# Transformer layer mixing attention, convolution and linear recurrence, with squared-ReLU feed-forward

A Trainium2 kernel in Tile, and a series of changes to it. Each change is traced through the code, then its result is given.

The kernel handles 2048 tokens in two halves: `inproj` normalises and projects, three mixers (windowed attention, convolution, linear recurrence) run as the generator `mixers(h)`, and `outproj`, `up` and `down` finish each half. Matmul operands are split into a rounded high part and a remainder, many of them in the tiles `X(i)`, and `up` and `down` combine seven block products each. `tick` takes one generator step at a time between main matmuls, so mixer work fills gaps on the engines. Mixer results pass through DRAM scratch: `oscr` holds attention outputs, `wscr` their weights over the three patterns, and `mscr` the convolution and recurrence channels. Tile orders conflicting accesses as the code writes them, and the tags `M`, `W` and those of the PSUM banks hand out slots that are released after a tile's last reader.

## The inputs

The reference program's inputs, by name, type and shape:

~~~text
x: float32 [1, 2048, 1024]
norm1_g: float32 [1, 1024]
w_in: float32 [1, 1024, 2432]
conv_dw_w: float32 [1, 31, 256]
conv_dw_b: float32 [1, 256]
conv_ln_g: float32 [1, 256]
conv_ln_b: float32 [1, 256]
lru_conv_w: float32 [1, 4, 384]
lru_conv_b: float32 [1, 384]
lru_wa: float32 [1, 6, 64, 64]
lru_ba: float32 [1, 384]
lru_wx: float32 [1, 6, 64, 64]
lru_bx: float32 [1, 384]
lru_lambda: float32 [1, 384]
w_out: float32 [1, 1024, 1024]
norm2_g: float32 [1, 1024]
w_up: float32 [1, 1024, 4096]
w_down: float32 [1, 4096, 1024]
final_g: float32 [1024]
~~~

## The kernel

This version passes the check below. Parts that the changes do not touch are left out, as marked.

~~~python
import numpy as np
import concourse.bass as bass
import concourse.tile as tile
from concourse import mybir
F32 = mybir.dt.float32
F32R = mybir.dt.float32r
AF = mybir.ActivationFunctionType
OP = mybir.AluOpType
PSUM = bass.MemoryType.PSUM
P = 128
D = 1024
S = 2048
HS = 1024
NB = 512
KT = D // P
F = 4096
HD = 64
KH = KT // 2
TCKW = {"schedule_with_timeline_sim": False}
FT = F // P
NSET = FT // 2
MEAN = 256.0 / D
RMS_EPS = 1e-6
LN_EPS = 1e-5
TAPS = 31
LTAPS = 4
PATTERNS = ((128, 1), (512, 4), (2048, 16))
MASK = -1.0e30
LOW = -10_000_000
Q_T, K_T, V_T, CA_T, CG_T, LG_T, LX_T = 0, 3, 6, 9, 11, 13, 16
MIX_ORDER = [3, 4, 5, 6, 7, 0, 1, 2]
COLUMN_ORDER = ([11, 9, 12, 10, 0, 3, -1, 1, 4, 2, 5, 16, 13, 17, 14, 18, 15],
                [11, 9, 12, 10, 0, 3, 1, 4, 2, 5, 16, 13, 17, -1, 14, 18, 15])
VW = 3 * P
A11, A12, A22, S1, S2, S3, S4, A21 = range(8)
OUT_SHARE, UP_SHARE, DOWN_SHARE = 0.7, 1.0, 1.0
T_AT = ((2, 3), (16, 17), (8, 9), (10, 11), (12, 13), (14, 15))
S_AT = ((0, 1), (4, 5), (6, 7), (18, 19), (20, 21), (22, 23))
PRODUCTS = (1, 2, 7, 6, 4, 5, 3)
MOVING = {1: A11, 2: A12, 7: S3, 6: S2, 4: A22, 5: S1, 3: S4}
VEC = {}
# ... lines 42 to 47 left out
VEC_N = _n
CONST_N = 6 * 256 + P
# ... lines 50 to 70 left out
def body(tc, xt, w_in, w_v, w_out, w_up, w_down, vecs, lru_wa, lru_wx, consts, out):
    nc = tc.nc
    pools = {}
    def pool(name, bufs, space=None, **kw):
        if space is not None:
            kw["space"] = space
        cm = tc.tile_pool(name=name, bufs=bufs, **kw)
        pools[name] = cm
        return cm.__enter__()
    def close(*names):
        for name in names:
            pools.pop(name).__exit__(None, None, None)
# ... lines 83 to 85 left out
    pool("edge", 1, side="right").tile([P, 8], F32, name="edge")
# ... lines 87 to 89 left out
    rounded = [(xa if i < 6 else xb).tile([P, 4 * HS], F32R, name=f"rounded{i}") for i in range(7)]
# ... lines 91 to 94 left out
    def X(i):
        return rounded[i // 4][:, i % 4 * HS:(i % 4 + 1) * HS]
    def ring(tiles):
        at = [0]
        def take():
            at[0] += 1
            return tiles[(at[0] - 1) % len(tiles)]
        return take
    slot = ring([X(i) for i in range(24)])
    wide_ring = ring([X(24 + i // 2)[:, i % 2 * NB:(i % 2 + 1) * NB] for i in range(8)])
    tmp_tile = ring([fp.tile([P, NB], F32, name=f"tmp{i}") for i in range(3)])
    raw_tile = ring([fp.tile([P, NB], F32, name=f"raw{i}") for i in range(5)])
    row_tile = ring([fp.tile([P, HS], F32, name=f"row{i}") for i in range(2)])
    def z_tile():
        return zp.tile([P, HS], F32, name="z", tag="Z")
    def wide_tile():
        return wp.tile([P, HS + 32], F32, name="wide", tag="W")
    def work(h):
        return wide_tile() if h == 0 else mtile()
    def mtile():
        return mp.tile([P, 544], F32, name="m", tag="M")
    def work_pair(h):
        if h == 0:
            t = wp.tile([P, HS + 32], F32R, name="wr", tag="W")
            return t[:, :NB], t[:, NB:HS]
        return tuple(mp.tile([P, 544], F32R, name="mr", tag="M")[:, :NB] for _ in range(2))
    def main_bank():
        return pm.tile([P, NB], F32, name="mm", tag="mm")
    def mix_bank():
        return px.tile([P, NB], F32, name="mb", tag="mb")
    def conv_bank():
        return pc.tile([P, NB], F32, name="cb", tag="cb")
    def low():
        return tc.high_priority(offset=LOW)
    def first():
        return tc.high_priority()
# ... lines 131 to 149 left out
    ident = cst.tile([P, P], F32, name="ident")
    ones_d = cst.tile([P, P], F32, name="ones_d")
    ones_cr = cst.tile([P, P], F32R, name="ones_cr")
    vec = cst.tile([P, VEC_N], F32, name="vec")
# ... lines 154 to 156 left out
    eps_r = cst.tile([P, 1], F32, name="eps_r")
    nc.gpsimd.memset(eps_r, RMS_EPS)
    eps_l = cst.tile([P, 1], F32, name="eps_l")
    nc.gpsimd.memset(eps_l, LN_EPS)
    rcol = [cst.tile([P, HS // P], F32, name=f"rcol{h}") for h in range(2)]
    splus = cst.tile([P, 16], F32, name="splus")
    stat = [cst.tile([P, 96], F32, name=f"stat{h}") for h in range(2)]
    ncol = [cst.tile([P, 48], F32, name=f"ncol{h}") for h in range(2)]
    def v(name, i=0, n=1):
        at = VEC[name][0] + i
        return vec[:, at:at + n]
    def setup():
# ... lines 169 to 179 left out
        zero = cst.tile([P, 32], F32, name="zero")
# ... lines 181 to 201 left out
        nc.vector.tensor_scalar(w[4], w[2], -8.0, None, op0=OP.mult)
    def split(raw, h, l, scale=None):
        if scale is None:
            nc.scalar.copy(h, raw)
            nc.vector.tensor_sub(l, raw, h.bitcast(F32))
        else:
            nc.scalar.activation(h, raw, AF.Copy, scale=scale)
            nc.vector.scalar_tensor_tensor(l, raw, scale, h.bitcast(F32), op0=OP.mult, op1=OP.subtract)
    def load_w(src):
        n = src.shape[-1]
        raw = raw_tile()[:, :n]
        nc.sync.dma_start(raw, src)
        h, l = wide_ring()[:, :n], wide_ring()[:, :n]
        split(raw, h, l)
        return h, l
# ... lines 217 to 229 left out
    def sum_squares(sq, k, blk, src):
        cols = slice(blk * NB, (blk + 1) * NB)
        if k == 0:
            nc.scalar.activation(sq[:, cols], src, AF.Square)
        else:
            t = tmp_tile()
            nc.scalar.activation(t, src, AF.Square)
            nc.vector.tensor_add(sq[:, cols], sq[:, cols], t)
    def total(bank, ones, pair):
        h, l = pair
        with first():
            nc.tensor.matmul(bank, ones, h, start=True, stop=False)
            nc.tensor.matmul(bank, ones, l, start=False, stop=True)
    def quarter_mean(bank, pair):
        nc.tensor.matmul(bank, ones_cr, pair[0], start=True, stop=False)
        nc.tensor.matmul(bank, ones_cr, pair[1], start=False, stop=True)
# ... lines 246 to 277 left out
    def inproj(h, after=None):
# ... lines 279 to 303 left out
        def norm():
            for blk in range(2):
                cols = slice(blk * NB, (blk + 1) * NB)
                pair = [X((8 if h else 16) + i)[:, cols] for i in range(2)]
                split(sq[:, cols], *pair)
                bank = main_bank() if h else (mix_bank, conv_bank)[blk]()
                quarter_mean(bank, pair)
                nc.scalar.activation(r1[:, cols], bank, AF.Sqrt, bias=eps_r, scale=MEAN)
                nc.vector.reciprocal(r1[:, cols], r1[:, cols])
# ... lines 313 to 353 left out
        def project_v():
# ... lines 355 to 358 left out
            nc.sync.dma_start(rows, rscr[tok].rearrange("(c p) -> c p", p=P))
            bank = (main_bank if h else conv_bank)()
            nc.tensor.transpose(bank[:, 0:HS // P], rows, ident[0:8, 0:8])
            nc.scalar.copy(rcol[h], bank[:, :HS // P])
            for c0 in range(0, HS // P, 4):
                banks = [main_bank()[:, :VW] for _ in range(4)]
                for k in range(KT):
                    wh, wl = load_w(w_v[k])
                    ah, al = acts[k]
                    for i, bank in enumerate(banks):
                        c = slice((c0 + i) * P, (c0 + i + 1) * P)
                        nc.tensor.matmul(bank, ah[:, c], wh, start=k == 0, stop=False)
                        nc.tensor.matmul(bank, ah[:, c], wl, start=False, stop=False)
# ... lines 372 to 379 left out
        for n, grp in enumerate(cols_):
            if grp[0] < 0:
                project_v()
                continue
            if after is not None:
                after(n)
            src = lambda t, q: w_in[t if t < V_T else t - 3][:, q * NB:(q + 1) * NB]
            if n == 0 and h == 0:
                project(src, grp, acts, KT, evac, (KT - 2, norm))
            elif n == 0:
                project(src, grp, acts, KT, lambda t, b_: held.append((t, b_)))
                norm()
                for t, b_ in held:
                    evac(t, b_)
            else:
                project(src, grp, acts, KT, evac)
    def loads(h):
        return nc.gpsimd if h else nc.sync
    def stores(h):
        return nc.gpsimd if h else nc.sync
    def conv_taps(t0, n, early, tiles=(0, 1)):
        tile_, q = wide_tile if early else mtile, nc.sync if early else nc.gpsimd
        us, ys = [], []
        for t in tiles:
            us.append(tile_())
            q.dma_start(us[-1][:, :n + 30], uscr[t][:, t0 + 2:t0 + n + 32])
            ys.append(tile_()[:, :n])
        yield 0
        yield 0
        for k in range(TAPS):
            for t, u, a in zip(tiles, us, ys):
                w = v("conv_dw_w", t * TAPS + k)
                if k == 0:
                    nc.vector.tensor_scalar(a, u[:, 0:n], w, v("conv_dw_b", t), op0=OP.mult, op1=OP.add)
                else:
                    nc.vector.scalar_tensor_tensor(a, u[:, k:k + n], w, a, op0=OP.mult, op1=OP.add)
            if len(tiles) == 2 or k % 2 == 0:
                yield 1.5
        return ys
    def conv_norm(t0, yc, early):
        tile_, q = wide_tile if early else mtile, nc.sync if early else nc.gpsimd
        s = tile_()[:, :NB]
        nc.vector.tensor_add(s, yc[0], yc[1])
        pair = work_pair(0 if early else 1)
        split(s, *pair)
        yield 1.4
        yield 0
        bank = conv_bank()
        total(bank, ones_cr, pair)
        yield 0
        for a in yc:
            nc.vector.tensor_sub(a, a, bank)
        q0 = tile_()[:, :NB]
        nc.scalar.activation(s, yc[0], AF.Square)
        nc.scalar.activation(q0, yc[1], AF.Square)
        yield 1.4
        nc.vector.tensor_add(q0, q0, s)
        pair = work_pair(0 if early else 1)
        split(q0, *pair)
        yield 1.4
        yield 0
        bank = conv_bank()
        total(bank, ones_cr, pair)
        yield 0
        nc.scalar.activation(s, bank, AF.Sqrt, bias=eps_l)
        nc.vector.reciprocal(s, s)
        yield 3.3
        for t, a in enumerate(yc):
            nc.vector.tensor_mul(a, a, s)
            nc.scalar.activation(a, a, AF.Silu, scale=v("conv_ln_g", t), bias=v("conv_ln_b", t))
        yield 1.4
        for t, a in enumerate(yc):
            q.dma_start(mscr[3 + t][:, t0:t0 + NB], a)
        yield 0
    def conv_whole(t0, n, early):
        ys = yield from conv_taps(t0, n, early)
        for c in range(0, n, NB):
            yield from conv_norm(t0 + c, [a[:, c:c + NB] for a in ys], early)
    def conv_ahead(t0):
        a, = yield from conv_taps(t0, HS, True, (0,))
        nc.sync.dma_start(cscr, a)
    def conv_rest(t0):
        for c in range(0, HS, NB):
            other = mtile()[:, :NB]
            nc.gpsimd.dma_start(other, cscr[:, c:c + NB])
            a, = yield from conv_taps(t0 + c, NB, False, (1,))
            yield from conv_norm(t0 + c, [other, a], False)
    state = cst.tile([P, 3], F32, name="state")
    def mtile_r():
        return mp.tile([P, 544], F32R, name="mr", tag="M")[:, :NB]
    def lru_mixer(h):
        n = HS if h == 0 else NB
        for t0 in range(h * HS, (h + 1) * HS, n):
            for t in range(3):
                x = work(h)
                gw = mtile_r()
                loads(h).dma_start(x[:, :n + 3], lscr[t][:, t0 + 29:t0 + n + 32])
                loads(h).dma_start(gw[:, :NB].bitcast(F32), gates_w[t])
                u = work(h)[:, :n]
                if h:
                    yield 0
                    yield 0
                nc.vector.tensor_scalar(u, x[:, 0:n], v("lru_conv_w", t * LTAPS), v("lru_conv_b", t), op0=OP.mult, op1=OP.add)
                for k in range(1, LTAPS):
                    if k == 2:
                        yield 1.3
                    nc.vector.scalar_tensor_tensor(u, x[:, k:k + n], v("lru_conv_w", t * LTAPS + k), u, op0=OP.mult, op1=OP.add)
                yield 1.5
                r, i = work(h)[:, :n], work(h)[:, :n]
                for c in range(0, n, NB):
                    uh, ul = work_pair(h)
                    split(u[:, c:c + NB], uh, ul)
                    yield 0.7
                    yield 0
                    for m, (dst, name) in enumerate(((r, "lru_ba"), (i, "lru_bx"))):
                        bank = mix_bank() if h and m else conv_bank()
                        wh, wl = (gw[:, part * P:(part + 1) * P] for part in (m, 2 + m))
                        with first():
                            nc.tensor.matmul(bank, wh, uh, start=True, stop=False)
                            nc.tensor.matmul(bank, wh, ul, start=False, stop=False)
                            nc.tensor.matmul(bank, wl, uh, start=False, stop=True)
                        nc.scalar.activation(dst[:, c:c + NB], bank, AF.Sigmoid, bias=v(name, t))
                    yield 0
                nc.vector.tensor_mul(u, u, i)
                gg = work(h)[:, :n]
                loads(h).dma_start(gg, gscr[t][:, t0:t0 + n])
                a = work(h)[:, :n]
                nc.scalar.activation(a, r, AF.Exp, scale=splus[:, 12 + t:13 + t])
                nc.scalar.activation(r, r, AF.Tanh, scale=splus[:, 9 + t:10 + t])
                yield 0.7
                nc.scalar.activation(i, a, AF.Square)
                nc.vector.scalar_tensor_tensor(r, i, 1.0, r, op0=OP.add, op1=OP.mult)
                nc.scalar.activation(r, r, AF.Sqrt)
                yield 0.7
                nc.vector.tensor_mul(u, u, r)
                init = 0.0 if t0 == 0 else state[:, t:t + 1]
                nc.vector.tensor_tensor_scan(i, a, u, init, OP.mult, OP.add)
                if t0 + n < S:
                    nc.vector.tensor_copy(state[:, t:t + 1], i[:, n - 1:n])
                yield 2.1
                nc.vector.tensor_mul(gg, gg, i)
                yield 0.7
                stores(h).dma_start(mscr[5 + t][:, t0:t0 + n], gg)
    def attn_loads(h):
        return nc.gpsimd
    def fetch_keys(h, g, bt, half):
        load = attn_loads(h).dma_start
        c0 = h * HS + bt * NB + half * 256
        back = (P, NB, HS)[g]
        own = slice(c0, c0 + 256)
        lead = 0 if c0 < back else P if g == 0 else 256
        width = lead + 256
        raw = mtile()[:, :NB]
        for a in range(2):
            ap = slice(a * HD, (a + 1) * HD)
            load(raw[ap, :].rearrange("p (j n) -> p j n", j=2), zscr[Q_T + g][:, own].rearrange("(j p) n -> p j n", j=2))
        lows = []
        for j in range(2 if lead else 1):
            kl = mtile_r()[:, :width if lead else NB]
            lows.append(kl)
            rows = slice(j * HD, (j + 1) * HD)
            for a in range(2):
                dst = kl[a * HD:(a + 1) * HD, :].bitcast(F32)
                if g == 0 and lead:
                    load(dst, zscr[K_T + g][rows, c0 - lead:c0 + 256])
                elif lead:
# ... lines 546 to 548 left out
                else:
                    load(dst.rearrange("p (j n) -> p j n", j=2), zscr[K_T + g][:, own].rearrange("(j p) n -> p j n", j=2))
        vv = mtile()[:, :width]
        vc = slice(g * P, (g + 1) * P)
        if g == 0:
            load(vv.rearrange("p (b c) -> p b c", c=P), vscr[c0 - lead:c0 + 256, vc].rearrange("(b p) c -> p b c", p=P))
        else:
            for at, t in ((lead, 0),) + (((0, back),) if lead else ()):
# ... lines 557 to 561 left out
                else:
# ... lines 563 to 565 left out
                    for e in range(2):
                        load(dst[e * HD:(e + 1) * HD], src[:, at_r:at_r + 2, e, :])
        return raw, lows, vv, lead
    def split_keys(raw, lows, vv, lead):
        qs = mtile_r()
        nc.scalar.copy(qs, raw)
        nc.vector.tensor_sub(qs[HD:, :], raw[HD:, :], qs[HD:, :].bitcast(F32))
        keys = []
        for kl in lows:
# ... lines 575 to 579 left out
    def attention(h):
        sets = [(g, bt, half) for g in range(3) for bt in range(2) for half in range(2)]
        t0 = h * HS
        def bias_of(g):
            b = mtile()[:, :NB]
            attn_loads(h).dma_start(b, consts[:, g * NB:(g + 1) * NB])
            return b
# ... lines 587 to 613 left out
        def run_done():
            if done:
                for f in done.pop(0):
                    f()
        for n, (g, bt, half) in enumerate(sets):
            for uu in range(2):
# ... lines 620 to 637 left out
                for j in range(2):
# ... lines 639 to 647 left out
                    nc.vector.tensor_tensor_reduce(
                        sb[:, j * 256 + lo:j * 256 + 256], src, bias[:, j * 256 + lo:(j + 1) * 256],
                        1.0, -3.0e38, OP.add, OP.max, top[:, j:j + 1])
                nc.vector.tensor_scalar(neg, top, -1.0, None, op0=OP.mult)
                yield 1.2
                if pending is not None:
                    pending()
                    pending = None
                for j in range(2):
                    pj = sb[:, j * 256 + lo:j * 256 + 256]
                    nc.scalar.activation(pj, pj, AF.Exp, bias=neg[:, j:j + 1], accum_out=tot[:, j:j + 1])
                if uu == 0 and n + 1 < len(sets):
                    got = fetch_keys(h, *sets[n + 1])
                if uu and half and bt and g < 2:
                    bias = bias_of(g + 1)
                run_done()
                def turned(g=g, bt=bt, u=u, sl=sl, prev=prev, before=before, own=own, ob=ob, sb=sb, vv=vv):
                    pt = mix_bank()
                    with first():
                        for i in range(4):
                            if i % 2 or prev:
                                nc.tensor.transpose(pt[:, i * P:(i + 1) * P], sb[:, i * P:(i + 1) * P], ident)
                    ps = mtile()[:, :NB]
                    if prev:
                        nc.scalar.copy(ps, pt)
# ... lines 673 to 675 left out
                    def values():
                        for j in range(2):
                            hp = slice(j * HD, (j + 1) * HD)
                            with first():
                                if prev:
                                    c = slice(before + j * HD, before + (j + 1) * HD)
                                    nc.tensor.matmul(ob[hp, sl], vv[:, c], ps[:, j * 256:j * 256 + P], start=True, stop=False)
                                c = slice(own + j * HD, own + (j + 1) * HD)
                                nc.tensor.matmul(ob[hp, sl], vv[:, c], ps[:, j * 256 + P:j * 256 + 256], start=not prev, stop=True)
                        if u == 3:
                            batch_end(g, bt, ob)
                    return values
                turn = turned
                if uu and n + 1 < len(sets):
                    qs, keys, vv, lead = split_keys(*got)
                    yield 1.8
# ... lines 692 to 700 left out
    def store_stats(h, g):
        st = stat[h][:, 32 * g:32 * (g + 1)]
        dst = sscr[g][h * HS:(h + 1) * HS]
        if g == 0:
            stores(h).dma_start(dst.rearrange("(u p) f -> p u f", p=P), st.rearrange("p (u f) -> p u f", f=4))
        elif g == 1:
            stores(h).dma_start(dst.rearrange("(b s r) f -> s b r f", b=2, r=4), st.rearrange("p (b r f) -> p b r f", b=2, r=4))
        else:
            for e in range(2):
                stores(h).dma_start(dst.rearrange("(s u e) f -> e s u f", u=8, e=2)[e],
                                    st[e * HD:(e + 1) * HD].rearrange("p (u f) -> p u f", f=4))
    def combine(h):
        t0 = h * HS
        ml = mtile()
        both = ml[:, 128:320].rearrange("p (g w f) -> p g w f", g=3, f=4)
        m = ml[:, 0:48].rearrange("p (g w) -> p g w", g=3)
        l = ml[:, 48:96].rearrange("p (g w) -> p g w", g=3)
        top, tot = ml[:, 96:112], ml[:, 112:128]
        for j in range(2):
            for g in range(3):
                loads(h).dma_start(both[j * HD:(j + 1) * HD, g], sscr[g][t0:t0 + HS].rearrange("(c w) f -> c w f", w=16))
        yield 0
        yield 0
        yield 0
        for j in range(2):
            jp = slice(j * HD, (j + 1) * HD)
            nc.vector.tensor_copy(m[jp], both[jp, :, :, j])
            nc.vector.tensor_copy(l[jp], both[jp, :, :, 2 + j])
        def wide(a):
            return a.unsqueeze(1).to_broadcast([P, 3, 16])
        nc.vector.tensor_max(top, m[:, 0, :], m[:, 1, :])
        nc.vector.tensor_max(top, top, m[:, 2, :])
        nc.vector.tensor_tensor(m, m, wide(top), OP.subtract)
        nc.scalar.activation(m, m, AF.Exp)
        yield 1.2
        nc.vector.tensor_tensor(l, l, m, OP.mult)
        nc.vector.tensor_add(tot, l[:, 0, :], l[:, 1, :])
        nc.vector.tensor_add(tot, tot, l[:, 2, :])
        nc.vector.reciprocal(tot, tot)
        nc.vector.tensor_tensor(m, m, wide(tot), OP.mult)
        yield 1.2
        for g in range(3):
            for j in range(2):
                stores(h).dma_start(wscr[g][j, t0:t0 + HS].rearrange("(c w) -> c w", w=16), m[j * HD:(j + 1) * HD, g, :])
        yield 0
    def mixers(h):
        yield from attention(h)
        yield from combine(h)
        if h:
            yield from conv_rest(HS)
        else:
            yield from conv_whole(0, HS, True)
        yield from lru_mixer(h)
    aside, chores, credit = [None], [], [0.0]
    def chore():
        if chores and next(chores[0], chores) is chores:
            chores.pop(0)
    mains, seen = {}, [0]
    held_engines = (mybir.EngineType.PE, mybir.EngineType.DVE, mybir.EngineType.Activation)
    def tick(share):
        chore()
        credit[0] = min(credit[0] + share, 2.0 * share)
        if aside[0] is None or credit[0] <= 0:
            return
        traced = nc.cur_bb.bb.instructions
        for i in traced[seen[0]:]:
            mains[i.engine] = i
        at = len(traced)
        cost = next(aside[0], None)
        for i in traced[at:]:
            if i.engine in held_engines and i.engine in mains:
                tc.add_manual_dep(i, mains[i.engine].name, mybir.DependencyInfo(
                    mybir.DependencyClass.NoSync, mybir.DependencyReason.DATA), reason="step")
        seen[0] = len(traced)
        if cost is None:
            aside[0] = None
        else:
            credit[0] -= cost
    def hi(i):
        return X(i)[:, :NB]
    def lo(i):
        return X(i)[:, NB:]
    def f32(a):
        return a.bitcast(F32)
    def halves(raw, h, l):
        nc.scalar.copy(h, raw)
        nc.vector.tensor_sub(l, raw, f32(h))
    OPS = {A11: (0, 1, 8, 9), S2: (2, 24, 10, 11), S3: (3, 25, 12, 13), S1: (4, 5, 14, 15), A12: (6, 26, 16, 17),
           S4: (7, 27, 18, 19), A22: (20, 21, 22, 23)}
    ACTS = (16, 8)
    CHANNELS = (0, 4, 1, 5, 2, 6, 3, 7)
    def out_at(n):
        return 1 - n // 4 % 2, n % 4 + n // 8 * 4
    shares = {}
    def share_load(h, m, n):
        t0 = h * HS + m * NB
        w = shares[m, n] = mtile()[:, :NB]
        for j in range(2):
            nc.gpsimd.dma_start(w[j * HD:(j + 1) * HD, :], wscr[MIX_ORDER[n]][j:j + 1, t0:t0 + NB].to_broadcast([HD, NB]))
    def act_load(h, m, n0, n1):
        i, t0 = ACTS[m] + n0, h * HS + m * NB
        k = MIX_ORDER[n0]
        if k < 3:
            for n in range(n0, n1):
                g = MIX_ORDER[n]
                nc.sync.dma_start(f32(lo(ACTS[m] + n)), oscr[g][:, t0:t0 + NB])
                if (m, n) not in shares:
                    share_load(h, m, n)
            return
        dst = rounded[i // 4].rearrange("p (s b n) -> p s b n", s=4, b=2)[:, i % 4:i % 4 + n1 - n0, 1, :]
        nc.sync.dma_start(f32(dst), mscr[k:k + n1 - n0, :, t0:t0 + NB].rearrange("k p n -> p k n"))
    def act_split(m, n):
        i = ACTS[m] + n
        x = f32(lo(i))
        if (m, n) in shares:
            w = shares.pop((m, n))
            nc.vector.tensor_mul(w, w, x)
            x = w
        halves(x, hi(i), lo(i))
    def out_pair(w, pairs):
        if w in (2, 3):
            return X(20 + 2 * w), X(21 + 2 * w)
        i = w % 4 * 2
        return pairs[i:i + 2]
    def out_load(w, pairs):
        nc.sync.dma_start(f32(out_pair(w, pairs)[1]), out_w[CHANNELS[w]])
    def out_split(w, pairs):
        wh, wl = out_pair(w, pairs)
        halves(f32(wl), wh, wl)
    def out_matmuls(n, pairs, banks, ks):
        m, w = out_at(n)
        wh, wl = out_pair(w, pairs)
        bank = banks[n % 4]
        b0 = ACTS[m]
        for k in ks:
            sl = slice(k * P, (k + 1) * P)
            nc.tensor.matmul(bank, wh[:, sl], hi(b0 + k), start=k == 0, stop=False)
            nc.tensor.matmul(bank, wh[:, sl], lo(b0 + k), start=False, stop=False)
            nc.tensor.matmul(bank, wl[:, sl], hi(b0 + k), start=False, stop=k == KT - 1)
    def out_first(pairs):
        out_load(0, pairs)
        out_load(1, pairs)
        for n0, n1 in ((0, 2), (2, 4), (4, 5), (5, 8)):
            act_load(0, 1, n0, n1)
        last_act = next(i for i in reversed(nc.cur_bb.bb.instructions) if i.engine == mybir.EngineType.Activation)
        with tc.issue_after(last_act):
            out_split(0, pairs)
            for n in range(KT):
                act_split(1, n)
    def out_second(h, pairs):
        if not h:
            out_load(2, pairs)
            out_load(3, pairs)
        for n0, n1 in ((0, 2), (2, 4), (4, 5), (5, 8)):
            act_load(h, 0, n0, n1)
    def low_tiles(h):
        lp = pool(f"low{h}", 1, side="right", reuse_waits="tile")
        wraw = lp.tile([P, 4 * NB], F32, name="wraw")
        more = [lp.tile([P, HS], F32R, name=f"pair{5 + i}") for i in range(3)]
        plain = lp.tile([P, 3 * NB], F32, name="low")
        rest = [lp.tile([P, NB], F32, name=f"low{i}") for i in range(13)]
        at = [wraw[:, i * NB:(i + 1) * NB] for i in range(4)] + [plain[:, i * NB:(i + 1) * NB] for i in range(3)] + rest
        return wraw, plain, at, more
    class Weights:
        def __init__(self, wraw, plain, at, pairs):
            self.wraw, self.plain, self.at, self.pairs = wraw, plain, at, pairs
        def load(self, f):
            at = self.at
            nc.sync.dma_start(at[2], w_up[f][:, 2 * NB:3 * NB])
            nc.sync.dma_start(at[0], w_up[f][:, 0:NB])
            nc.sync.dma_start(at[4 + f % 2 * 2], w_up[f][:, NB:2 * NB])
        def sums(self, f):
            at, b22 = self.at, self.at[4 + f % 2 * 2]
            nc.vector.tensor_sub(at[3], at[2], at[0])
            nc.vector.tensor_sub(at[2], b22, at[2])
            nc.vector.tensor_sub(at[1], b22, at[3])
        def first(self):
            halves(self.wraw[:, :HS], self.pairs[0], self.pairs[1])
        def second(self):
            halves(self.wraw[:, HS:], self.pairs[2], self.pairs[3])
        def load_plain(self, f):
            nc.sync.dma_start(self.at[5], w_up[f][:, 3 * NB:])
        def before_fourth(self):
            nc.vector.tensor_sub(self.at[7], self.at[5], self.at[1])
        def plain_(self, f):
            halves(self.plain[:, f % 2 * NB:f % 2 * NB + HS], self.pairs[4], self.pairs[5])
        def fourth(self):
            halves(self.at[7], self.pairs[6][:, :NB], self.pairs[6][:, NB:])
        def of(self, i, f):
            if i == 4:
                return self.pairs[6][:, :NB], self.pairs[6][:, NB:]
            n, c = {1: (0, 0), 6: (0, 1), 7: (2, 0), 5: (2, 1)}.get(i, (4, (i + f + 1) % 2))
            return [self.pairs[n + j][:, c * NB:(c + 1) * NB] for j in range(2)]
    def sp_order():
        queued, mark = [], [len(nc.cur_bb.bb.instructions)]
        def in_order():
            for i in nc.cur_bb.bb.instructions[mark[0]:]:
                if i.engine == mybir.EngineType.SP:
                    if queued:
                        tc.add_manual_dep(i, queued[-1].name, mybir.DependencyInfo(
                            mybir.DependencyClass.NoSync, mybir.DependencyReason.DATA), reason="queue")
                    queued.append(i)
            mark[0] = len(nc.cur_bb.bb.instructions)
        return in_order
    def outproj(h, wts, banks, begun):
        at, pairs = wts.at, wts.pairs
        e_at = [mtile()[:, :NB] for _ in range(4)] if h else at[16:19]
        es = len(e_at)
        sq, sqt = (at[12], at[14]), at[19]
        names = (A21, A22, S1, A11, A12)
        tiles = [dict(zip(names, [at[i] for i in where])) for where in (
            (0, 1, 2, 3, 4), (5, 6, 7, 13, 15), (11, 5, 9, 7, 13), (10, 8, 3, 15, 17))]
        def where(n):
            m, w = out_at(n)
            return m, CHANNELS[w], slice(h * HS + m * NB, h * HS + (m + 1) * NB)
        def residual(n):
            m, d, tok = where(n)
            nc.sync.dma_start(e_at[n % es], xt[d][:, tok])
# ... lines 919 to 985 left out
    def split_op(op, k, src):
        halves(src, hi(OPS[op][k]), lo(OPS[op][k]))
    def up(h, wts, banks, rest, prologue):
# ... lines 989 to 992 left out
        OF = {1: A11, 2: A12, 3: S4, 4: A22, 5: S1, 6: S2, 7: S3}
        def product(i, f, bank, fresh):
            wh, wl = wts.of(i, f)
            for k in range(KH):
                x = OPS[OF[i]][k]
                sl = slice(k * P, (k + 1) * P)
                kw = {} if fresh else {"skip_group_check": True}
                nc.tensor.matmul(bank, wh[:, sl], hi(x), start=fresh and k == 0, stop=False, **kw)
                nc.tensor.matmul(bank, wh[:, sl], lo(x), start=False, stop=False, **kw)
                nc.tensor.matmul(bank, wl[:, sl], hi(x), start=False, stop=k == KH - 1, **kw)
        def put(q, f, t):
            nc.sync.dma_start(fscr[h, q, f], t)
        def squared(t, src):
            with first():
                nc.scalar.activation(t, src, AF.Relu)
            nc.scalar.activation(t, t, AF.Square)
# ... lines 1009 to 1026 left out
            def extra(stage):
                if not f:
                    start_of(stage)
                elif last:
                    prologue(stage)
# ... lines 1032 to 1126 left out
        def t_tiles(t):
            return [X(i) for i in T_AT[t % 6]]
        def s_tiles(g):
            return [X(i) for i in S_AT[g % 6]]
        def two(a):
            return a.rearrange("p (k n) -> p k n", k=2)
        def s_load(g):
            n, kp = divmod(g, 8)
            nc.sync.dma_start(two(f32(s_tiles(g)[1])),
                              fscr[h, MOVING[PRODUCTS[n]], 2 * kp:2 * kp + 2].rearrange("k p n -> p k n"))
        def s_split(g):
            sh, sl = s_tiles(g)
            halves(f32(sl), sh, sl)
# ... lines 1140 to 1142 left out
            def block(dst, a, b):
                rows = slice(16 * a + 2 * kp, 16 * a + 2 * kp + 2)
                nc.sync.dma_start(two(dst), w_down[rows, :, b * NB:(b + 1) * NB].rearrange("k p n -> p k n"))
# ... lines 1146 to 1151 left out
        def t_sum(t):
            n, kp = divmod(t, 8)
            i = PRODUCTS[n]
            if i in (7, 5):
                nc.vector.tensor_sub(kept[kp], kept[kp], second[t % 3])
            elif i == 6:
                nc.vector.tensor_add(kept[kp], kept[kp], second[t % 3])
            elif i == 4:
                nc.vector.tensor_sub(kept[kp], second[t % 3], kept[kp])
        def t_split(t):
            n, kp = divmod(t, 8)
            th, tl = t_tiles(t)
            halves(f32(tl) if n == 0 else second[t % 3] if PRODUCTS[n] == 3 else kept[kp], th, tl)
# ... lines 1165 to 1191 left out
    def down(h, steps, banks, hooks):
        s_load, s_split, s_tiles, t_load, t_sum, t_split, t_tiles, kept, second = steps
        lp = pool(f"early{h}", 1, reuse_waits="tile")
        kept.extend(lp.tile([P, HS], F32, name=f"kept{i}") for i in range(8))
        u = lp.tile([P, 4 * NB], F32, name="u")
        rp = pool(f"late{h}", 1, side="right", reuse_waits="tile")
        z0, z1 = (rp.tile([P, 4 * NB], F32, name=f"z{i}") for i in range(2))
        mrow = rp.tile([P, HS], F32, name="mrow")
        sq = {m: rp.tile([P, NB], F32, name=f"sum{m}") for m in (1, 0)}
        tmps = [rp.tile([P, NB], F32, name=f"square{i}") for i in range(2)]
        vv = rp.tile([P, 4 * NB], F32, name="v")
        sp = pool(f"second{h}", 1, side="right", reuse_waits="tile")
        second.extend(sp.tile([P, HS], F32, name=f"second{i}") for i in range(3))
        def part(t, j):
            return t[:, j * NB:(j + 1) * NB]
        def tok(m):
            return slice(h * HS + m * NB, h * HS + (m + 1) * NB)
        def three(t):
            return t.rearrange("p (j n) -> p j n", j=4)
        def res_load(z, m, dh):
            nc.sync.dma_start(three(z), xscr[4 * dh:4 * dh + 4, :, tok(m)].rearrange("j p n -> p j n"))
        def res_scale(z, m):
            nc.vector.tensor_mul(three(z), three(z), mrow[:, m * NB:(m + 1) * NB].unsqueeze(1).to_broadcast([P, 4, NB]))
        def squares(m, z, fresh):
            for j in range(4):
                if fresh and j == 0:
                    nc.scalar.activation(sq[m], part(z, j), AF.Square)
                else:
                    t = tmps[j % 2]
                    nc.scalar.activation(t, part(z, j), AF.Square)
                    nc.vector.tensor_add(sq[m], sq[m], t)
                if j % 2:
                    yield
# ... lines 1225 to 1286 left out
        def ahead(g):
            for name, to, do in (("s load", 6, s_load), ("s split", 3, s_split), ("sum", 4, t_sum), ("split", 3, t_split), ("load", 6, t_load)):
                while upto[name] < min(g + to, 56):
                    do(upto[name])
                    upto[name] += 1
# ... lines 1292 to 1302 left out
        def evac(i, j):
            if i == 1:
                nc.scalar.copy(part(u, j), banks[j])
            elif i == 7:
                nc.scalar.copy(part(vv, j), banks[j])
            elif i == 6:
                nc.vector.tensor_add(part(u, j), part(u, j), banks[j])
            else:
                z = {2: z0, 4: z1, 5: z0, 3: vv}[i]
                nc.vector.tensor_add(part(z, j), part(z, j), banks[j])
        def aside_of(n, kp):
            i = PRODUCTS[n]
            if i == 2:
# ... lines 1316 to 1318 left out
                elif kp == 3:
                    res_scale(z0, 0)
            elif i == 6 and kp == 0:
                res_load(z1, 1, 0)
            elif i == 4:
# ... lines 1324 to 1341 left out
        for g in range(56):
# ... lines 1343 to 1349 left out
            for x in range(8):
                j, kk = divmod(x, 2) if edge else (x % 4, x // 4)
                matmuls(g, j, kk)
                if kp == 7 and kk:
                    with first():
                        evac(i, j)
                if x in (3, 7) and (kp, x) not in ((7, 7), (0, 3)):
                    tick(DOWN_SHARE)
            if kp == 7:
                if i == 6:
                    nc.vector.tensor_add(vv, vv, u)
                elif i == 2:
                    chores.append(squares(0, z0, True))
                    nc.scalar.dma_start(yscr[:, :, tok(0)].rearrange("j p n -> p j n"), three(z0))
                elif i == 4:
                    chores.append(squares(1, z1, True))
                elif i == 5:
                    chores.append(finish(1, (z1, z0)))
            in_order()
        def again():
            nc.gpsimd.dma_start(three(z1), yscr[:, :, tok(0)].rearrange("j p n -> p j n"))
        return finish(0, (z1, vv), again)
    def run(gen):
        for _ in gen:
            pass
# ... lines 1375 to 1382 left out
    def left_pairs(h):
        bp = pool(f"pairs{h}", 1, reuse_waits="tile")
        return [bp.tile([P, HS], F32R, name=f"pair{i}") for i in range(5)]
    pairs = []
    def between(n):
        if n == 4:
            with tc.high_priority(offset=-1000):
                run(conv_ahead(HS))
        elif n == len(COLUMN_ORDER[1]) - 2:
            close("wide")
            pairs.extend(left_pairs(0))
            out_first(pairs)
# ... lines 1395 to 1397 left out
    next(aside[0])
    seen[0] = len(nc.cur_bb.bb.instructions)
    main = pool("banks", 1, PSUM, reuse_waits="tile")
    banks = [main.tile([P, NB], F32, name=f"bank{i}") for i in range(4)]
    begun = 0
    for h in range(2):
        wraw, plain, at, more = low_tiles(h)
        pairs = pairs + more
        wts = Weights(wraw, plain, at, pairs)
        rest = outproj(h, wts, banks, begun)
        steps = down_steps(h)
        up(h, wts, banks, rest, down_prologue(steps))
        close(f"low{h}", f"pairs{h}", f"xb{h}")
        state_ = {}
        def hooks(kp):
            if kp == 0:
                while aside[0] is not None:
                    tick(1e9)
            elif h == 0 and kp == 1:
                close("early0")
                nb = pool("xb1", 1, reuse_waits="tile")
                rounded[6] = nb.tile([P, 4 * HS], F32R, name="rounded7")
                state_["pairs"] = left_pairs(1)
                for n in range(5, 8):
                    share_load(1, 1, n)
            elif h == 0 and kp == 2:
                out_load(0, state_["pairs"])
            elif h == 0:
                for n0, n1 in ((), ((0, 2),), ((2, 4),), ((4, 5), (5, 6)), ((6, 8),), ())[kp - 2]:
                    act_load(1, 1, n0, n1)
                if kp in (3, 5, 6):
                    out_load({3: 1, 5: 2, 6: 3}[kp], state_["pairs"])
                if kp > 3:
                    act_split(1, 2 * kp - 8)
                    act_split(1, 2 * kp - 7)
                if kp == 5:
                    out_split(0, state_["pairs"])
        tail = down(h, steps, banks, hooks)
        close(f"second{h}")
        if h:
            while chores:
                chore()
            run(tail)
            close("early1", "late1")
        else:
            pairs = state_["pairs"]
            out_matmuls(0, pairs, banks, range(KT))
            out_second(1, pairs)
            while chores:
                chore()
            for _ in range(4):
# ... lines 1449 to 1457 left out
_LAUNCH = (("xt", (KT, P, S)), ("w_in", (16, P, KT * P)), ("w_v", (KT, P, VW)), ("w_out", (KT, P, KT * P)), ("w_up", (NSET, P, 4 * NB)),
           ("w_down", (FT, P, D)), ("vecs", (P, VEC_N)), ("lru_wa", (6, HD, HD)), ("lru_wx", (6, HD, HD)),
           ("consts", (P, CONST_N)))
def kernel(**inputs):
# ... lines 1462 to 1464 left out
    def lhs(w, m):
        return w.reshape(KT, P, m, P).transpose(2, 1, 0, 3).reshape(m, P, KT * P)
    def chan(x):
        return x.reshape(-1, x.shape[-1] // P, P).transpose(2, 1, 0).reshape(P, -1)
    arrays = {
        "xt": a["x"][0].T.reshape(KT, P, S),
        "w_in": lhs(np.concatenate([a["w_in"][0][:, :V_T * P], a["w_in"][0][:, CA_T * P:]], axis=1), 16),
        "w_v": a["w_in"][0][:, V_T * P:CA_T * P].reshape(KT, P, VW),
        "w_out": lhs(a["w_out"][0].reshape(KT, P, D)[MIX_ORDER].reshape(D, D), KT),
        "w_up": lhs(a["w_up"][0], FT).reshape(2, NSET, P, 2, NB)[[0, 1, 1, 0], :, :, [0, 1, 0, 1]].transpose(1, 2, 0, 3).reshape(NSET, P, 4 * NB),
        "w_down": a["w_down"][0].reshape(FT, P, D),
# ... lines 1476 to 1482 left out
    args = [nc.dram_tensor(f"in_{n}", shape, F32, kind="ExternalInput").ap() for n, shape in _LAUNCH]
    out = nc.dram_tensor("out", (KT, P, S), F32, kind="ExternalOutput").ap()
# ... lines 1485 to 1490 left out
~~~

## The check

Each version is built for the chip and then run in the instruction-level simulator with its race detector on. The run must end, and the outputs must be finite and agree with the reference within bounds. A version can fail by a data race (a PSUM bank conflict among them), a semaphore race, a deadlock, NaN or inf, wrong values, a read of memory that it has not written, or a refusal by the build. The simulator fills memory that was never written with NaN and refuses most reads of bytes that still belong to an earlier tile. Tile gives a tile its slot at its first write; tiles of one tag take their slots in the order in which the code first writes them, while other ready work may be reordered; a deadlock over slots is found when the kernel is built.

## Change 1, to the kernel above

~~~diff
--- before.py
+++ after.py
@@ -1423,7 +1423,7 @@
             elif h == 0 and kp == 2:
                 out_load(0, state_["pairs"])
             elif h == 0:
-                for n0, n1 in ((), ((0, 2),), ((2, 4),), ((4, 5), (5, 6)), ((6, 8),), ())[kp - 2]:
+                for n0, n1 in ((), ((0, 2),), ((2, 4), (5, 6)), ((4, 5), (6, 8)), (), ())[kp - 2]:
                     act_load(1, 1, n0, n1)
                 if kp in (3, 5, 6):
                     out_load({3: 1, 5: 2, 6: 3}[kp], state_["pairs"])
~~~

The change regroups the `act_load(1, 1, …)` calls in `hooks`, so that channel 5 is loaded at `kp` 4 and channels 6 and 7 at `kp` 5. Two things are to be checked: whether each `act_split(1, n)` is written after the load of its channel, and whether the matmuls of `down` that read `X(13)`, `X(14)` and `X(15)` as `t_tiles` come before the loads that overwrite them.

`hooks` writes its loads before its splits, and at `kp` it splits channels 2·kp−8 and 2·kp−7. Channels 0 and 1 are loaded at 3 and split at 4; 2 and 3 at 4 and 5. Channels 4 and 5 are loaded at 5 and 4 and split at 6; 6 and 7 at 5 and 7. Every split follows its load.

Channel n goes to `lo(8 + n)`. `close("early0")` at `kp` 1 frees `kept`, which `t_split` reads up to product 5, so `hooks` belongs to product 3, g = 48 to 55. `T_AT[t % 6]` gives g = 52 (`kp` 4) the tiles `X(12)`, `X(13)` and g = 53 (`kp` 5) `X(14)`, `X(15)`; `ahead` splits them by g = 50 and 51. The loop of `down` is printed from `for x in range(8)` to `in_order()` without `hooks`, so a step's hook precedes its `matmuls(g, j, kk)`.

Channel 5 thus overwrites half of `X(13)` before g = 52 reads it, and channels 6 and 7 overwrite halves of `X(14)` and `X(15)` before g = 53. Tile keeps this written order. The matmuls multiply attention outputs as weights, and `evac` adds the products to `vv`.

Verdict: it gives wrong values.

Result: the version gave wrong values.

~~~text
output 0 (1, 2048, 1024): relative error 7.034e-01 (under 2e-2 is asked for); farthest at (0, 193, 791): 173.17166137695312 for -53.10918045043945
~~~

## Change 2, to the kernel above

~~~diff
--- before.py
+++ after.py
@@ -800,13 +800,6 @@
     def act_load(h, m, n0, n1):
         i, t0 = ACTS[m] + n0, h * HS + m * NB
         k = MIX_ORDER[n0]
-        if k < 3:
-            for n in range(n0, n1):
-                g = MIX_ORDER[n]
-                nc.sync.dma_start(f32(lo(ACTS[m] + n)), oscr[g][:, t0:t0 + NB])
-                if (m, n) not in shares:
-                    share_load(h, m, n)
-            return
         dst = rounded[i // 4].rearrange("p (s b n) -> p s b n", s=4, b=2)[:, i % 4:i % 4 + n1 - n0, 1, :]
         nc.sync.dma_start(f32(dst), mscr[k:k + n1 - n0, :, t0:t0 + NB].rearrange("k p n -> p k n"))
     def act_split(m, n):
~~~

The change removes the branch of `act_load` for `k < 3`, so the attention channels are loaded from `mscr` like all the others, without `oscr` and without a share load. Two things are to be checked: whether rows 0 to 2 of `mscr` are written before `act_load` reads them, and whether every attention channel is multiplied by its `wscr` weight exactly once before `halves`.

`out_first` calls `act_load(0, 1, 5, 8)`. `MIX_ORDER[5]` is 0, so with the branch gone the load takes `mscr[0:3, :, 512:1024]`, three rows of 128 by 512. The stores into `mscr` are `mscr[3 + t]` in `conv_norm`, with t 0 and 1, and `mscr[5 + t]` in `lru_mixer`, with t 0 to 2: rows 3 to 7. `combine` stores only to `wscr`, and the attention outputs lie in `oscr[g]`, where the removed lines fetched them. Rows 0 to 2 hold the simulator's NaN filler, and this load reads nothing else.

`act_split(1, 5)` would then test `(m, n) in shares`. In `out_first` that entry is now missing, since `share_load` was called from the removed branch; only the three `share_load(1, 1, n)` calls in `hooks` remain. Attention channels would reach `halves` without their weight, a second fault. The NaN comes first, because the load runs before the split that reads its data.

Verdict: it produces NaN or inf.

Result: the version produced NaN or inf.

~~~text
NonfiniteError: mscr_117 has 196608 nan elements, 100%
~~~

## Change 3, to the kernel above

This one passes the check and is taken as given; a later change starts from it.

~~~diff
--- before.py
+++ after.py
@@ -457,7 +457,7 @@
             yield from conv_norm(t0 + c, [a[:, c:c + NB] for a in ys], early)
     def conv_ahead(t0):
         a, = yield from conv_taps(t0, HS, True, (0,))
-        nc.sync.dma_start(cscr, a)
+        nc.gpsimd.dma_start(cscr, a)
     def conv_rest(t0):
         for c in range(0, HS, NB):
             other = mtile()[:, :NB]
@@ -476,15 +476,15 @@
                 loads(h).dma_start(x[:, :n + 3], lscr[t][:, t0 + 29:t0 + n + 32])
                 loads(h).dma_start(gw[:, :NB].bitcast(F32), gates_w[t])
                 u = work(h)[:, :n]
-                if h:
-                    yield 0
-                    yield 0
+                e = n // NB
+                yield 0
+                yield 0
                 nc.vector.tensor_scalar(u, x[:, 0:n], v("lru_conv_w", t * LTAPS), v("lru_conv_b", t), op0=OP.mult, op1=OP.add)
                 for k in range(1, LTAPS):
                     if k == 2:
-                        yield 1.3
+                        yield 1.3 * e
                     nc.vector.scalar_tensor_tensor(u, x[:, k:k + n], v("lru_conv_w", t * LTAPS + k), u, op0=OP.mult, op1=OP.add)
-                yield 1.5
+                yield 1.5 * e
                 r, i = work(h)[:, :n], work(h)[:, :n]
                 for c in range(0, n, NB):
                     uh, ul = work_pair(h)
@@ -492,7 +492,7 @@
                     yield 0.7
                     yield 0
                     for m, (dst, name) in enumerate(((r, "lru_ba"), (i, "lru_bx"))):
-                        bank = mix_bank() if h and m else conv_bank()
+                        bank = mix_bank() if m else conv_bank()
                         wh, wl = (gw[:, part * P:(part + 1) * P] for part in (m, 2 + m))
                         with first():
                             nc.tensor.matmul(bank, wh, uh, start=True, stop=False)
@@ -743,6 +743,30 @@
             for j in range(2):
                 stores(h).dma_start(wscr[g][j, t0:t0 + HS].rearrange("(c w) -> c w", w=16), m[j * HD:(j + 1) * HD, g, :])
         yield 0
+        parts = [(b, g) for b in range(2) for g in range(3)]
+        held = []
+        def scale():
+            c, g, w, o = held.pop(0)
+            nc.vector.tensor_mul(o, o, w)
+            return c, g, o
+        for b, g in parts:
+            c = slice(t0 + b * NB, t0 + (b + 1) * NB)
+            w = mtile()[:, :NB]
+            for j in range(2):
+                loads(h).dma_start(w[j * HD:(j + 1) * HD, :], wscr[g][j:j + 1, c].to_broadcast([HD, NB]))
+            o = mtile()[:, :NB]
+            loads(h).dma_start(o, oscr[g][:, c])
+            held.append((c, g, w, o))
+            yield 0
+            yield 0
+            if len(held) == 3:
+                c, g, o = scale()
+                yield 0.7
+                stores(h).dma_start(mscr[g][:, c], o)
+        while held:
+            c, g, o = scale()
+            yield 0.7
+            stores(h).dma_start(mscr[g][:, c], o)
     def mixers(h):
         yield from attention(h)
         yield from combine(h)
@@ -791,32 +815,14 @@
     CHANNELS = (0, 4, 1, 5, 2, 6, 3, 7)
     def out_at(n):
         return 1 - n // 4 % 2, n % 4 + n // 8 * 4
-    shares = {}
-    def share_load(h, m, n):
-        t0 = h * HS + m * NB
-        w = shares[m, n] = mtile()[:, :NB]
-        for j in range(2):
-            nc.gpsimd.dma_start(w[j * HD:(j + 1) * HD, :], wscr[MIX_ORDER[n]][j:j + 1, t0:t0 + NB].to_broadcast([HD, NB]))
     def act_load(h, m, n0, n1):
         i, t0 = ACTS[m] + n0, h * HS + m * NB
         k = MIX_ORDER[n0]
-        if k < 3:
-            for n in range(n0, n1):
-                g = MIX_ORDER[n]
-                nc.sync.dma_start(f32(lo(ACTS[m] + n)), oscr[g][:, t0:t0 + NB])
-                if (m, n) not in shares:
-                    share_load(h, m, n)
-            return
         dst = rounded[i // 4].rearrange("p (s b n) -> p s b n", s=4, b=2)[:, i % 4:i % 4 + n1 - n0, 1, :]
         nc.sync.dma_start(f32(dst), mscr[k:k + n1 - n0, :, t0:t0 + NB].rearrange("k p n -> p k n"))
     def act_split(m, n):
         i = ACTS[m] + n
-        x = f32(lo(i))
-        if (m, n) in shares:
-            w = shares.pop((m, n))
-            nc.vector.tensor_mul(w, w, x)
-            x = w
-        halves(x, hi(i), lo(i))
+        halves(f32(lo(i)), hi(i), lo(i))
     def out_pair(w, pairs):
         if w in (2, 3):
             return X(20 + 2 * w), X(21 + 2 * w)
@@ -1418,8 +1424,6 @@
                 nb = pool("xb1", 1, reuse_waits="tile")
                 rounded[6] = nb.tile([P, 4 * HS], F32R, name="rounded7")
                 state_["pairs"] = left_pairs(1)
-                for n in range(5, 8):
-                    share_load(1, 1, n)
             elif h == 0 and kp == 2:
                 out_load(0, state_["pairs"])
             elif h == 0:
~~~

## Change 4, to the kernel above

~~~diff
--- before.py
+++ after.py
@@ -792,11 +792,6 @@
     def out_at(n):
         return 1 - n // 4 % 2, n % 4 + n // 8 * 4
     shares = {}
-    def share_load(h, m, n):
-        t0 = h * HS + m * NB
-        w = shares[m, n] = mtile()[:, :NB]
-        for j in range(2):
-            nc.gpsimd.dma_start(w[j * HD:(j + 1) * HD, :], wscr[MIX_ORDER[n]][j:j + 1, t0:t0 + NB].to_broadcast([HD, NB]))
     def act_load(h, m, n0, n1):
         i, t0 = ACTS[m] + n0, h * HS + m * NB
         k = MIX_ORDER[n0]
@@ -804,8 +799,9 @@
             for n in range(n0, n1):
                 g = MIX_ORDER[n]
                 nc.sync.dma_start(f32(lo(ACTS[m] + n)), oscr[g][:, t0:t0 + NB])
-                if (m, n) not in shares:
-                    share_load(h, m, n)
+                w = shares[m, n] = mtile()[:, :NB]
+                for j in range(2):
+                    nc.gpsimd.dma_start(w[j * HD:(j + 1) * HD, :], wscr[g][j:j + 1, t0:t0 + NB].to_broadcast([HD, NB]))
             return
         dst = rounded[i // 4].rearrange("p (s b n) -> p s b n", s=4, b=2)[:, i % 4:i % 4 + n1 - n0, 1, :]
         nc.sync.dma_start(f32(dst), mscr[k:k + n1 - n0, :, t0:t0 + NB].rearrange("k p n -> p k n"))
@@ -1418,8 +1414,6 @@
                 nb = pool("xb1", 1, reuse_waits="tile")
                 rounded[6] = nb.tile([P, 4 * HS], F32R, name="rounded7")
                 state_["pairs"] = left_pairs(1)
-                for n in range(5, 8):
-                    share_load(1, 1, n)
             elif h == 0 and kp == 2:
                 out_load(0, state_["pairs"])
             elif h == 0:
~~~

The change removes `share_load` and its early calls in `hooks`, and writes the same share loads inside `act_load`. Two things are to be checked: whether `shares[m, n]` is filled before `act_split` for every attention channel in both halves, and whether the `M` tiles, now first written at a later place in `down`, get their slots without a cycle of waits.

Every printed call of `act_load` that covers attention starts at channel 5 or 6: `(5, 8)` in `out_first` and `out_second`, `(5, 6)` and `(6, 8)` in `hooks`. `MIX_ORDER[5]` and `MIX_ORDER[6]` are 0 and 1, so `k < 3` holds and the loop assigns `shares[m, n]` a fresh tile for each n. Its source `wscr[g]`, with `g = MIX_ORDER[n]`, is the row `share_load` used. In `hooks`, channel 5 is loaded at `kp` 5 and split at 6, and channels 6 and 7 are loaded at 6 and split at 7. In `out_first` the splits follow the loads, and `out_second` makes its share loads where it made them before, so each share exists before `act_split` pops it.

At `kp` 0 the loop `while aside[0] is not None` has run the mixer generator to its end, so every reader of its `M` tiles is written before `kp` 5. At `kp` 6 the shares of 6 and 7 are first written before channel 5 is split, so three are alive together. `lru_mixer(1)` keeps `u`, `gw`, `uh` and `ul` at once, so `M` has at least four slots. The shares wait only for earlier work, and `act_split` releases them.

Verdict: it passes the check.

Result: the version passed the check.

## Change 5, on top of change 3

~~~diff
--- before.py
+++ after.py
@@ -457,7 +457,7 @@
             yield from conv_norm(t0 + c, [a[:, c:c + NB] for a in ys], early)
     def conv_ahead(t0):
         a, = yield from conv_taps(t0, HS, True, (0,))
-        nc.gpsimd.dma_start(cscr, a)
+        nc.sync.dma_start(cscr, a)
     def conv_rest(t0):
         for c in range(0, HS, NB):
             other = mtile()[:, :NB]
@@ -476,15 +476,15 @@
                 loads(h).dma_start(x[:, :n + 3], lscr[t][:, t0 + 29:t0 + n + 32])
                 loads(h).dma_start(gw[:, :NB].bitcast(F32), gates_w[t])
                 u = work(h)[:, :n]
-                e = n // NB
-                yield 0
-                yield 0
+                if h:
+                    yield 0
+                    yield 0
                 nc.vector.tensor_scalar(u, x[:, 0:n], v("lru_conv_w", t * LTAPS), v("lru_conv_b", t), op0=OP.mult, op1=OP.add)
                 for k in range(1, LTAPS):
                     if k == 2:
-                        yield 1.3 * e
+                        yield 1.3
                     nc.vector.scalar_tensor_tensor(u, x[:, k:k + n], v("lru_conv_w", t * LTAPS + k), u, op0=OP.mult, op1=OP.add)
-                yield 1.5 * e
+                yield 1.5
                 r, i = work(h)[:, :n], work(h)[:, :n]
                 for c in range(0, n, NB):
                     uh, ul = work_pair(h)
@@ -492,7 +492,7 @@
                     yield 0.7
                     yield 0
                     for m, (dst, name) in enumerate(((r, "lru_ba"), (i, "lru_bx"))):
-                        bank = mix_bank() if m else conv_bank()
+                        bank = mix_bank() if h and m else conv_bank()
                         wh, wl = (gw[:, part * P:(part + 1) * P] for part in (m, 2 + m))
                         with first():
                             nc.tensor.matmul(bank, wh, uh, start=True, stop=False)
~~~

The change returns the `cscr` store to `nc.sync` and restores the earlier yields and bank choice in `lru_mixer`, while the scaling stays in `combine`. Two things are to be checked: whether the loads and stores on `nc.sync` around the `cscr` store can all proceed without a cycle of slot waits, and whether the gate matmuls of `lru_mixer(0)` always find a free `conv_bank`.

`conv_ahead` takes two `W` tiles, one for the load in `conv_taps` and one for `a`. Its store to `cscr` fills no tile and so asks for no slot. It waits for the last of 31 vector taps, and their input `u` was loaded on `nc.sync` ahead of it. Nothing queued behind the store is needed for it to start, and its end releases the slot of `a`. `conv_rest` reads `cscr` on `nc.gpsimd`; Tile makes that load wait for the store, which by the Trainium skill's DMA page takes the completion semaphore, whichever queue stored.

For h = 0 the loop over `c` runs twice with two banks each, all from `conv_bank()`. Each bank takes three matmuls and one Sigmoid read, written directly after them. A later bank waits for such a read, which needs only work written earlier, so even one slot suffices.

For h = 1, `e` was 1 and both bank expressions agree. For h = 0 the generator loses six yields and 3 · 2.8 = 8.4 of cost, so it ends no later than in the version it starts from.

Verdict: it passes the check.

Result: the version passed the check.

## Change 6, on top of change 4

~~~diff
--- before.py
+++ after.py
@@ -795,13 +795,12 @@
     def act_load(h, m, n0, n1):
         i, t0 = ACTS[m] + n0, h * HS + m * NB
         k = MIX_ORDER[n0]
-        if k < 3:
-            for n in range(n0, n1):
-                g = MIX_ORDER[n]
-                nc.sync.dma_start(f32(lo(ACTS[m] + n)), oscr[g][:, t0:t0 + NB])
-                w = shares[m, n] = mtile()[:, :NB]
+        if k == 0:
+            for g in range(3):
+                nc.sync.dma_start(f32(lo(i + g)), oscr[g][:, t0:t0 + NB])
+                w = shares[m, n0 + g] = mtile()[:, :NB]
                 for j in range(2):
-                    nc.gpsimd.dma_start(w[j * HD:(j + 1) * HD, :], wscr[g][j:j + 1, t0:t0 + NB].to_broadcast([HD, NB]))
+                    nc.sync.dma_start(w[j * HD:(j + 1) * HD, :], wscr[g][j:j + 1, t0:t0 + NB].to_broadcast([HD, NB]))
             return
         dst = rounded[i // 4].rearrange("p (s b n) -> p s b n", s=4, b=2)[:, i % 4:i % 4 + n1 - n0, 1, :]
         nc.sync.dma_start(f32(dst), mscr[k:k + n1 - n0, :, t0:t0 + NB].rearrange("k p n -> p k n"))
~~~

The change makes `act_load` load all three attention channels when `k == 0`, and moves their share loads from `nc.gpsimd` to `nc.sync`. Two things are to be checked: whether every call that covers attention channels, the `(5, 6)` and `(6, 8)` calls in `hooks` included, takes them from `oscr`, and whether `down` has finished reading `X(14)` and `X(15)` when they are loaded.

`MIX_ORDER` is `[3, 4, 5, 6, 7, 0, 1, 2]`. The `(5, 8)` calls and the `(5, 6)` call in `hooks` have `k` = 0 and take three channels from `oscr`. The call `act_load(1, 1, 6, 8)` at `kp` 6 has `k` = `MIX_ORDER[6]` = 1. It passes the test `k == 0` by and reaches the last line, which loads `mscr[1:3, :, 1536:2048]`, two rows of 128 by 512. The stores into `mscr` are `mscr[3 + t]` and `mscr[5 + t]`, rows 3 to 7; attention outputs lie in `oscr`. Rows 1 and 2 were never written, so this load reads only NaN.

The second place fails too. The `(5, 6)` call at `kp` 5 now also fills `lo(14)` and `lo(15)`. `T_AT[53 % 6]` gives `X(14)` and `X(15)` to g = 53, which is `kp` 5 of product 3, and the matmuls of a step come after its hook. They would read attention data as weights. That damage is finite and shows only when outputs are compared, while the NaN load one step later ends the run.

Verdict: it produces NaN or inf.

Result: the version produced NaN or inf.

~~~text
NonfiniteError: mscr_117 has 131072 nan elements, 100%
~~~

## Change 7, on top of change 4

~~~diff
--- before.py
+++ after.py
@@ -792,6 +792,11 @@
     def out_at(n):
         return 1 - n // 4 % 2, n % 4 + n // 8 * 4
     shares = {}
+    def share_load(h, m, n):
+        t0 = h * HS + m * NB
+        w = shares[m, n] = mtile()[:, :NB]
+        for j in range(2):
+            nc.gpsimd.dma_start(w[j * HD:(j + 1) * HD, :], wscr[MIX_ORDER[n]][j:j + 1, t0:t0 + NB].to_broadcast([HD, NB]))
     def act_load(h, m, n0, n1):
         i, t0 = ACTS[m] + n0, h * HS + m * NB
         k = MIX_ORDER[n0]
@@ -801,7 +806,7 @@
                 nc.sync.dma_start(f32(lo(ACTS[m] + n)), oscr[g][:, t0:t0 + NB])
                 w = shares[m, n] = mtile()[:, :NB]
                 for j in range(2):
-                    nc.gpsimd.dma_start(w[j * HD:(j + 1) * HD, :], wscr[g][j:j + 1, t0:t0 + NB].to_broadcast([HD, NB]))
+                    nc.sync.dma_start(w[j * HD:(j + 1) * HD, :], wscr[g][j:j + 1, t0:t0 + NB].to_broadcast([HD, NB]))
             return
         dst = rounded[i // 4].rearrange("p (s b n) -> p s b n", s=4, b=2)[:, i % 4:i % 4 + n1 - n0, 1, :]
         nc.sync.dma_start(f32(dst), mscr[k:k + n1 - n0, :, t0:t0 + NB].rearrange("k p n -> p k n"))
~~~

The change defines `share_load` again without adding a call to it, and moves the share loads inside `act_load` from `nc.gpsimd` to `nc.sync`. Two things are to be checked: whether each share load on `nc.sync` is ordered after the `wscr` stores it reads, and whether its wait for an `M` slot can end without a DMA queued behind it on `nc.sync`.

`combine(h)` stores `wscr[g][j, ...]` through `stores(h)`, which is `nc.sync` for h = 0 and `nc.gpsimd` for h = 1. A share load reads those rows. Tile tracks reads after writes and sets the waits itself; the Trainium skill's DMA page says a shared queue does not order two DMAs, only the completion semaphore does. The move therefore neither gives nor takes order. `act_load` already reads on `nc.sync` the `mscr` rows that `stores(1)` writes on `nc.gpsimd`.

The shares stay at the same places in the code, so they ask for `M` slots in the same order. `out_first` reads `mscr` rows from `lru_mixer(0)`, the last part of `mixers(0)`, so the readers of its `M` tiles stand earlier. `hooks` drains `aside[0]` at `kp` 0, before the shares of `kp` 5 and 6. The DMAs of the h = 1 mixers into `M` come from `attn_loads(h)`, `loads(1)` and `conv_rest`, all on `nc.gpsimd`. Slots are thus released by work already written, and not by loads behind the share on `nc.sync`. The definition of `share_load` emits nothing.

Verdict: it passes the check.

Result: the version passed the check.

## Change 8, to the kernel above

~~~diff
--- before.py
+++ after.py
@@ -1418,8 +1418,6 @@
                 nb = pool("xb1", 1, reuse_waits="tile")
                 rounded[6] = nb.tile([P, 4 * HS], F32R, name="rounded7")
                 state_["pairs"] = left_pairs(1)
-                for n in range(5, 8):
-                    share_load(1, 1, n)
             elif h == 0 and kp == 2:
                 out_load(0, state_["pairs"])
             elif h == 0:
~~~

The change removes the three early `share_load(1, 1, n)` calls from `hooks`, which leaves the share loads to `act_load`. Two things are to be checked: whether `(m, n) not in shares` holds at each `act_load` of an attention channel, so that a fresh share is loaded before its `act_split`, and whether the later first writes of these `M` tiles get slots without a cycle of waits.

The keys in question are (1, 5), (1, 6) and (1, 7). `out_first` fills them through `act_load(0, 1, 5, 8)`, and its loop `for n in range(KT)` calls `act_split(1, n)`, which removes them with `shares.pop((m, n))`. At `kp` 5 `act_load(1, 1, 5, 6)` finds (1, 5) absent and calls `share_load(1, 1, 5)`, with t0 = 1024 + 512 = 1536. At `kp` 6 `act_load(1, 1, 6, 8)` does the same for 6 and 7. Channel 5 is split at `kp` 6 and channels 6 and 7 at `kp` 7, each after its share load. Keys (0, n) are outside the diff.

The three tiles now get their slots at `kp` 5 and 6 instead of 1. The generator in `aside[0]` was run out at `kp` 0, so the readers of its `M` tiles are all written before. At `kp` 6 the loads precede the splits, so three shares are alive together. `lru_mixer(1)` holds `u`, `gw`, `uh` and `ul` at once, so `M` has four slots or more. No share waits for work written after it.

Verdict: it passes the check.

Result: the version passed the check.
